# Moving the query statistics and meta-query weight transposes from TensorE to 32x32 VectorE block transposes

A Trainium2 kernel in Tile, reviewed for correctness before it was run.

## The reference

~~~python
import math
import jax, jax.numpy as jnp
from jax import lax
import numpy as np
D_MODEL = 1024
BATCH = 1
SEQ = 512
DEPTH = 2
N_META = 16
POOL_WIDTH = D_MODEL // 2
POOL_WINDOWS = (2, 4, 8, 16)
POOL_GROUPS = len(POOL_WINDOWS)
POOL_GROUP_DIM = POOL_WIDTH // POOL_GROUPS
N_HEADS = 8
QK_NOPE_DIM = 64
QK_ROPE_DIM = 32
QK_HEAD_DIM = QK_NOPE_DIM + QK_ROPE_DIM
V_HEAD_DIM = 64
MLA_WIDTH = N_HEADS * V_HEAD_DIM
KV_LORA_RANK = 256
Q_LORA_RANK = 768
ROPE_THETA = 10000.0
NORM_EPS = 1e-6
Q_BLOCK = 128
MASK_VALUE = -1e30
IN_SPLITS = (POOL_WIDTH, POOL_WIDTH, Q_LORA_RANK, KV_LORA_RANK, QK_ROPE_DIM, MLA_WIDTH, D_MODEL, D_MODEL)
D_IN = sum(IN_SPLITS)
IN_SPLIT_POINTS = tuple(int(v) for v in np.cumsum(IN_SPLITS)[:-1])
kernel_name = "hybrid_pool_mla_gated_trunk"
def rmsnorm(x, gain):
    xf = x.astype(jnp.float32)
    inv = lax.rsqrt(jnp.mean(xf * xf, axis=-1, keepdims=True) + NORM_EPS)
    return (xf * inv * gain.astype(jnp.float32)).astype(x.dtype)
def apply_rope(x, pos):
    half = x.shape[-1] // 2
    inv_freq = ROPE_THETA ** (-jnp.arange(half, dtype=jnp.float32) / half)
    ang = pos.astype(jnp.float32)[..., None] * inv_freq
    cos = jnp.cos(ang)[:, :, None, :]
    sin = jnp.sin(ang)[:, :, None, :]
    xf = x.astype(jnp.float32)
    x1, x2 = xf[..., :half], xf[..., half:]
    return jnp.concatenate([x1 * cos - x2 * sin, x2 * cos + x1 * sin], axis=-1).astype(x.dtype)
def pool_mix(u, w_group, scale):
    B, L, _ = u.shape
    ug = u.reshape(B, L, POOL_GROUPS, POOL_GROUP_DIM).astype(jnp.float32)
    csum = jnp.cumsum(ug, axis=1)
    t1 = jnp.arange(1, L + 1, dtype=jnp.float32)
    means = []
    for g, w in enumerate(POOL_WINDOWS):
        s = csum[:, :, g]
        lag = jnp.pad(s, ((0, 0), (w, 0), (0, 0)))[:, :L]
        cnt = jnp.minimum(t1, float(w))[None, :, None]
        means.append((s - lag) / cnt)
    mixed = (jnp.stack(means, axis=2) - ug).astype(u.dtype)
    y = jnp.einsum('blgc,gcd->blgd', mixed, w_group)
    return y.reshape(B, L, POOL_WIDTH) * scale
def causal_block_attention(q, k, v):
    B, L = q.shape[0], q.shape[1]
    pad_front = (-N_META) % Q_BLOCK
    pad_back = (-(L + pad_front)) % Q_BLOCK
    padw = ((0, 0), (pad_front, pad_back), (0, 0), (0, 0))
    q, k, v = jnp.pad(q, padw), jnp.pad(k, padw), jnp.pad(v, padw)
    n_blocks = q.shape[1] // Q_BLOCK
    scale = 1.0 / math.sqrt(QK_HEAD_DIM)
    outs = []
    for i in range(n_blocks):
        q0 = i * Q_BLOCK
        kend = q0 + Q_BLOCK
        s = jnp.einsum('bqhd,bkhd->bhqk', q[:, q0:kend], k[:, :kend]).astype(jnp.float32) * scale
        qi = jnp.arange(q0, kend)[:, None]
        ki = jnp.arange(kend)[None, :]
        valid = (ki <= qi) & (ki >= pad_front)
        s = jnp.where(valid, s, MASK_VALUE)
        p = jax.nn.softmax(s, axis=-1).astype(v.dtype)
        outs.append(jnp.einsum('bhqk,bkhd->bqhd', p, v[:, :kend]))
    o = jnp.concatenate(outs, axis=1)
    return o[:, pad_front:pad_front + L]
def mla(c_q_raw, c_kv_raw, k_rope_raw, pos, g_qa, g_kva, w_q_b, w_kv_b, g_qn, g_kn):
    B, L, _ = c_q_raw.shape
    c_q = rmsnorm(c_q_raw, g_qa)
    c_kv = rmsnorm(c_kv_raw, g_kva)
    q = (c_q @ w_q_b).reshape(B, L, N_HEADS, QK_HEAD_DIM)
    kv = (c_kv @ w_kv_b).reshape(B, L, N_HEADS, QK_NOPE_DIM + V_HEAD_DIM)
    k_nope, v = kv[..., :QK_NOPE_DIM], kv[..., QK_NOPE_DIM:]
    k_pe = jnp.broadcast_to(k_rope_raw[:, :, None, :], (B, L, N_HEADS, QK_ROPE_DIM))
    k = jnp.concatenate([k_nope, k_pe], axis=-1)
    q = rmsnorm(q, g_qn)
    k = rmsnorm(k, g_kn)
    q = jnp.concatenate([q[..., :QK_NOPE_DIM], apply_rope(q[..., QK_NOPE_DIM:], pos)], axis=-1)
    k = jnp.concatenate([k[..., :QK_NOPE_DIM], apply_rope(k[..., QK_NOPE_DIM:], pos)], axis=-1)
    o = causal_block_attention(q, k, v)
    return o.reshape(B, L, MLA_WIDTH)
def setup_inputs(seed: int = 0) -> dict:
    key = jax.random.key(seed)
    ks = jax.random.split(key, 18)
    f32 = jnp.float32
    def nrm(k, shape, scale):
        return jax.random.normal(k, shape, f32) * scale
    def gain(k, shape):
        return 1.0 + 0.02 * jax.random.normal(k, shape, f32)
    x = jax.random.normal(ks[0], (BATCH, SEQ, D_MODEL), f32)
    offset = jax.random.randint(ks[1], (BATCH, 1), 0, 4096, dtype=jnp.int32)
    positions = offset + jnp.arange(SEQ, dtype=jnp.int32)[None, :]
    return {
        "x": x,
        "positions": positions,
        "meta_tokens": nrm(ks[2], (N_META, D_MODEL), 1.0),
        "norm_gain": gain(ks[3], (DEPTH, D_MODEL)),
        "w_in": nrm(ks[4], (DEPTH, D_MODEL, D_IN), D_MODEL ** -0.5),
        "pool_w_group": nrm(ks[5], (DEPTH, POOL_GROUPS, POOL_GROUP_DIM, POOL_GROUP_DIM), POOL_GROUP_DIM ** -0.5),
        "pool_scale": gain(ks[6], (DEPTH, POOL_WIDTH)),
        "pool_w_up": nrm(ks[7], (DEPTH, POOL_WIDTH, D_MODEL), POOL_WIDTH ** -0.5),
        "q_a_norm_gain": gain(ks[8], (DEPTH, Q_LORA_RANK)),
        "kv_a_norm_gain": gain(ks[9], (DEPTH, KV_LORA_RANK)),
        "w_q_b": nrm(ks[10], (DEPTH, Q_LORA_RANK, N_HEADS * QK_HEAD_DIM), Q_LORA_RANK ** -0.5),
        "w_kv_b": nrm(ks[11], (DEPTH, KV_LORA_RANK, N_HEADS * (QK_NOPE_DIM + V_HEAD_DIM)), KV_LORA_RANK ** -0.5),
        "q_norm_gain": gain(ks[12], (DEPTH, QK_HEAD_DIM)),
        "k_norm_gain": gain(ks[13], (DEPTH, QK_HEAD_DIM)),
        "mla_w_up": nrm(ks[14], (DEPTH, MLA_WIDTH, D_MODEL), MLA_WIDTH ** -0.5),
        "w_out": nrm(ks[15], (DEPTH, D_MODEL, D_MODEL), (D_MODEL * 2 * DEPTH) ** -0.5),
    }
def reference(x, positions, meta_tokens, norm_gain, w_in, pool_w_group, pool_scale, pool_w_up,
              q_a_norm_gain, kv_a_norm_gain, w_q_b, w_kv_b, q_norm_gain, k_norm_gain, mla_w_up, w_out):
    B = x.shape[0]
    meta = jnp.broadcast_to(meta_tokens[None].astype(x.dtype), (B, N_META, D_MODEL))
    h_res = jnp.concatenate([meta, x], axis=1)
    meta_pos = jnp.broadcast_to(jnp.arange(N_META, dtype=jnp.int32)[None], (B, N_META))
    pos = jnp.concatenate([meta_pos, positions + N_META], axis=1)
    for l in range(DEPTH):
        h = rmsnorm(h_res, norm_gain[l])
        proj = h @ w_in[l]
        u_pool, z_pool, c_q, c_kv, k_rope, z_mla, g_pool, g_mla = jnp.split(proj, IN_SPLIT_POINTS, axis=-1)
        y_pool = (pool_mix(u_pool, pool_w_group[l], pool_scale[l]) * jax.nn.silu(z_pool)) @ pool_w_up[l]
        o_mla = mla(c_q, c_kv, k_rope, pos, q_a_norm_gain[l], kv_a_norm_gain[l], w_q_b[l], w_kv_b[l],
                    q_norm_gain[l], k_norm_gain[l])
        y_mla = (o_mla * jax.nn.silu(z_mla)) @ mla_w_up[l]
        merged = jax.nn.sigmoid(g_pool) * y_pool + jax.nn.sigmoid(g_mla) * y_mla
        h_res = h_res + merged @ w_out[l]
    return h_res[:, N_META:]
_drawn_inputs = setup_inputs
def setup_inputs(seed=0):
    import zlib
    import numpy as np
    out = dict(_drawn_inputs(seed))
    spreads = {}
    factors = {'meta_tokens': 3.559,
     'norm_gain': 8.0,
     'pool_scale': 8.0,
     'q_a_norm_gain': 8.0,
     'kv_a_norm_gain': 8.0,
     'q_norm_gain': 8.0,
     'k_norm_gain': 8.0}
    for name, (base, spread) in spreads.items():
        noise = np.random.default_rng([zlib.crc32(name.encode()), seed]).standard_normal(out[name].shape)
        drawn = base * np.exp(spread * noise) if base else spread * noise
        out[name] = __import__('jax').numpy.asarray(drawn.astype(out[name].dtype))
    for name, factor in factors.items():
        out[name] = (out[name] * factor).astype(out[name].dtype)
    return out
~~~

## The kernel before

This version passed the check below.

Parts that the change does not touch are left out, as marked.

~~~python
import math
from contextlib import ExitStack
import numpy as np
import concourse.bass as bass
import concourse.tile as tile
from concourse import mybir
from concourse._compat import with_exitstack
F32 = mybir.dt.float32
F32R = mybir.dt.float32r
BF16 = mybir.dt.bfloat16
I32 = mybir.dt.int32
AF = mybir.ActivationFunctionType
ALU = mybir.AluOpType
AX = mybir.AxisListType
AP = bass.AP
P = 128
DEPTH = 2
D = 1024
SEQ = 512
NM = 16
T = SEQ + NM
HALF = T // 2
W = 528
WU = 544
H = 8
QK = 96
EPS = 1e-6
NEG = -1e30
TWO_PI = 2.0 * math.pi
SWAP = [i ^ 16 for i in range(32)]
MAGIC = float(1.5 * 2.0 ** 23)
MT_CKV = 0
MT_U = 2
MT_ZP = 6
MT_CQ = 10
MT_GP = 16
MT_ZM = 24
MT_GM = 28
C_ID, C_MASK = 0, 128
C_IK, C_IR = 256, 272
C_KPE, C_CQ = 284, 292
C_MM, C_VBD, C_INVF, C_CNT = 300, 316, 324, 325
N_CONST = 389
G_H, G_CKV, G_CQ, G_QN, G_QR, G_KN, G_KR, G_PS = 0, 8, 10, 16, 17, 18, 19, 20
N_GAIN = 24
FILL = (2950.0, 2850.0)
RESERVE = ("gm5", "gm5")
LAG = 2000.0
SPL = 240
RET = 12500.0
WARM = 8
# ... lines 52 to 54 left out
PI_A = cut(TWO_PI, 10)
PI_B = cut(TWO_PI - PI_A, 10)
PI_C = float(np.float32(TWO_PI - PI_A - PI_B))
@with_exitstack
def trunk(ctx, tc, xT, xrow, mrow, pos, win, wkr, wqb, wkb, wvb, wgr, wpu, wmu, wout, gains, const, yT):
    nc = tc.nc
    pe, act, dve, gp, sp = nc.tensor, nc.scalar, nc.vector, nc.gpsimd, nc.sync
    cp = ctx.enter_context(tc.tile_pool(name="cp", bufs=1))
    sl = ctx.enter_context(tc.tile_pool(name="sl", bufs=1))
    wp = ctx.enter_context(tc.tile_pool(name="wp", bufs=2))
    tp = ctx.enter_context(tc.tile_pool(name="tp", bufs=2))
    sm = ctx.enter_context(tc.tile_pool(name="sm", bufs=1))
    dp = ctx.enter_context(tc.tile_pool(name="dp", bufs=1, space=bass.MemoryType.DRAM))
    pp = ctx.enter_context(tc.tile_pool(name="pp", bufs=1, space=bass.MemoryType.PSUM))
    uid = [0]
    def nm(s):
        uid[0] += 1
        return f"{s}_{uid[0]}"
    def slot(tag, dt=F32, bufs=1, w=W):
        return sl.tile([P, w], dt, tag=tag, name=nm(tag), bufs=bufs)
    def tmp(w=W):
        return tp.tile([P, w], F32, tag="tmp", name=nm("tmp"), bufs=3)
    def sqt():
        return tp.tile([P, HALF], F32, tag="sq", name=nm("sq"), bufs=14)
    def mmt():
        return pp.tile([P, 512], F32, tag="mm", name=nm("mm"), bufs=4)
    def sct():
        return pp.tile([P, 512], F32, tag="S", name=nm("S"), bufs=3)
    FULL = [(0, HALF), (HALF, T)]
    XTOK = [(NM, T)]
    cst = cp.tile([P, N_CONST], F32, name="cst")
    gn = cp.tile([P, DEPTH * N_GAIN], F32, name="gn")
    xb = cp.tile([P, 8, W], F32, name="xb")
    early = []
    def fetch(src, n, raw, eng):
        eng.dma_start(raw[:, :n], src)
        return raw
    def rawt():
        return wp.tile([P, 512], F32, tag="raw", name=nm("raw"), bufs=3)
    early.append(slot("rinv"))
    act.dma_start(early[0][:, 0:512], win[0, MT_CKV, :, 0:512])
    first = sp.dma_start(gn, gains)
    sp.dma_start(xb[:, 0, :T], xT[:, 0, :])
    early.append(fetch(win[0, MT_CKV + 1, :, 0:512], 512, rawt(), sp))
    sp.dma_start(xb[:, 1, :T], xT[:, 1, :])
    xt = [xb[:, k] for k in range(8)]
    warm = cp.tile([P, 1], F32, name="warm")
    gp.memset(warm, 0.0)
    act.activation(warm, warm, AF.Copy)
    posb = slot("u3", I32)
    ident = cst[:, C_ID:C_ID + P]
    ones = cp.tile([P, P], F32, name="ones")
    dve.memset(ones, 1.0)
    wps = pp.tile([P, 512], F32, tag="o", name="wps", bufs=1)
    for i in range(WARM):
        pe.matmul(wps[:, 0:P], ones, ones, start=True, stop=True)
    maskw = cp.tile([P, 512], BF16, name="maskw")
    gp.memset(maskw[:, :512 - P], 0.0)
    identr = cp.tile([P, P], F32R, name="identr")
    def other_loads(made):
        for k in range(2, 8):
            behind(sp.dma_start(xb[:, k, :T], xT[:, k, :]), made)
            if k in (3, 4):
                raw = rawt()
                behind(sp.dma_start(raw, win[0, MT_CKV + k - 3, :, 512:1024]), made)
                early.append(raw)
        behind(sp.dma_start(cst, const), made)
        behind(sp.dma_start(posb[:, :T], pos.partition_broadcast(P)), made)
        dve.tensor_copy(maskw[:, 512 - P:], cst[:, C_MASK:C_MASK + P])
        dve.tensor_copy(identr, ident)
    tcos = cp.tile([P, T], F32, name="tcos")
    tsin = cp.tile([P, T], F32, name="tsin")
    qhl = [[cp.tile([P, T], F32R, name=f"qhl{i}{j}") for j in range(2)] for i in range(2)]
    for j in range(2):
        gp.memset(qhl[0][j][96:128, :].bitcast(F32), 0.0)
        gp.memset(qhl[1][j][32:64, :].bitcast(F32), 0.0)
    vt = cp.tile([P, 4, H, P], F32R, name="vt")
    class Gemm:
        def __init__(self, name, src, width, evac=None, xs=None, segs=None, body=None):
            self.name, self.src, self.width, self.alloc = name, src, width, mmt
            self.evac, self.xs, self.segs, self.body = evac, xs, segs, body
            self.spare = False
    loads = [0]
    def wload(src, n, spare):
        raw = early.pop(0) if early else fetch(src, n, rawt(), sp)
        loads[0] += 1
        pool, th, tl, nb = (tp, "th", "tl", 2) if loads[0] <= 2 or spare else (wp, "whi", "wlo", 3)
        hi = pool.tile([P, W if pool is tp else 512], F32R, tag=th, name=nm("whi"), bufs=nb)
        lo = pool.tile([P, W if pool is tp else 512], F32R, tag=tl, name=nm("wlo"), bufs=nb)
        act.activation(hi[:, :n], raw[:, :n], AF.Copy)
        dve.tensor_sub(lo[:, :n], raw[:, :n], hi[:, :n].bitcast(F32))
        return hi, lo
    def mm3(out, wh, wl, xh, xl, start, stop):
        pe.matmul(out, wh, xh, start=start, stop=False)
        pe.matmul(out, wh, xl, start=False, stop=False)
        newest[0] = pe.matmul(out, wl, xh, start=False, stop=stop)
    newest = [None]
    plan = []
    done = set()
    def stream():
        flat = [(g_, c) for g_ in plan for c in range(0, g_.width, 512)]
        flat[1], flat[2] = flat[2], flat[1]
        def load(i):
            g_, c = flat[i]
            n = min(512, g_.width - c)
            return wload(g_.src[:, c:c + n], n, g_.spare)
        ahead = []
        for i in range(4):
            ahead.append(load(i))
            yield 0.0
        for i, (g_, c) in enumerate(flat):
# ... lines 166 to 171 left out
            else:
                xs = g_.xs()
                K = len(xs)
# ... lines 175 to 220 left out
    def fill_now(ns):
        end = clk[0] + ns
        while clk[0] < end and step():
            pass
    def split(hi, lo, src, a, b):
        act.activation(hi[:, a:b], src, AF.Copy)
        return dve.tensor_sub(lo[:, a:b], src, hi[:, a:b].bitcast(F32))
    def follow(ins, other):
        tc.add_manual_dep(ins.ins, other.ins.name,
                          mybir.DependencyInfo(mybir.DependencyClass.NoSync, mybir.DependencyReason.SCHED_ONLY))
    def behind(ins, other):
        tc.add_manual_dep(ins.ins, other.ins.name,
# ... lines 233 to 254 left out
    scr = dp.tile([P, 8, SEQ], F32, name="scr")
    nsr = [dp.tile([4, T], F32, name=f"nsr{l}") for l in range(DEPTH)]
    ndr = [dp.tile([3, T], F32, name=f"ndr{l}") for l in range(DEPTH)]
    ksr = [dp.tile([H, T], F32, name=f"ksr{l}") for l in range(DEPTH)]
    kdr = [dp.tile([H, T], F32, name=f"kdr{l}") for l in range(DEPTH)]
    hbuf = [(slot(f"hh{k}", F32R), slot(f"hl{k}", F32R)) for k in range(8)]
    class Layer:
# ... lines 262 to 292 left out
        def row_sums(self):
            sx = sm.tile([P, 2, 5], F32, tag="sx", name=nm("sx"))
# ... lines 295 to 314 left out
        def norm_sums(self):
# ... lines 316 to 350 left out
            C = T // 16
            parts = lambda d: d.rearrange("i (s c) -> s i c", c=C)
            fill_now(2600)
            nq = sm.tile([16, 4, C], F32, tag="nq", name=nm("nq"))
            na, nt, ny = (sm.tile([16, n, C], F32, tag=t, name=nm(t)) for t, n in (("na2", 2), ("nt2", 2), ("ny2", 3)))
            sp.dma_start(nq, parts(raw))
            dve.tensor_scalar(na[:, 0, :], nq[:, 0, :], 1.0 / D, EPS, op0=ALU.mult, op1=ALU.add)
            dve.scalar_tensor_tensor(out=na[:, 0, :], in0=nq[:, 1, :], scalar=1.0 / D, in1=na[:, 0, :],
                                     op0=ALU.mult, op1=ALU.add)
            dve.tensor_scalar(na[:, 1, :], na[:, 0, :], EPS, None, op0=ALU.mult)
            dve.tensor_scalar(ny[:, 2, :], na[:, 1, :], EPS, None, op0=ALU.mult)
            for m in range(2):
                dve.scalar_tensor_tensor(out=na[:, 1, :], in0=nq[:, 2 + m, :], scalar=1.0 / 256,
                                         in1=na[:, 1, :], op0=ALU.mult, op1=ALU.add)
            newton(ny[:, 0:2, :], na, nt)
            sp.dma_start(parts(norms), ny)
            self.inv, self.cinv = slot("rinv"), slot("q1")
            fill_now(RET / 2)
# ... lines 369 to 371 left out
            for i, d in enumerate((self.inv, self.cinv)):
                behind(sp.dma_start(d[:, 0:T], norms[i:i + 1, :].partition_broadcast(P)), newest[0])
            self.st = [sct(), sct()]
        def columns(self, i):
            c = sm.tile([P, 5], F32, tag=f"col{i}", name=nm("col"))
            row = ndr[self.l][i]
            behind(sp.dma_start(c[:, 0:4], row[NM:T].rearrange("(j p) -> p j", p=P)), newest[0])
            behind(sp.dma_start(c[:, 4:5], row[0:NM].rearrange("(a m b) -> a m b", a=1, b=1).to_broadcast([8, NM, 1])), newest[0])
            return c
        def ev_ckv(self, m):
            def ev(ps, a, b):
# ... lines 383 to 386 left out
                gc = self.g(G_CKV + m)
                act.activation(ch[:, a:b], ps, AF.Copy, scale=gc)
                dve.scalar_tensor_tensor(out=cl[:, a:b], in0=ps, scalar=gc, in1=ch[:, a:b].bitcast(F32),
                                         op0=ALU.mult, op1=ALU.subtract)
                self.csq_last = act.activation(self.csq[m][:, a:b], ps, AF.Square)
            return ev
        def kr_load(self):
            self.wk = slot("kn3")
            behind(sp.dma_start(self.wk[:, 0:256], wkr[self.l]), newest[0])
            v = self.wk[:, 0:256].rearrange("p (k m) -> p k m", k=8)
            g = gn[:, self.l * N_GAIN + G_H:self.l * N_GAIN + G_H + 8]
            gp.tensor_mul(v, v, g.unsqueeze(2).to_broadcast([P, 8, 32]))
        def kr_sums(self):
            self.kp = slot("kp")
            for a, b in FULL:
                ps = sct()
                for k in range(8):
                    g = 32 * (k % 4)
                    mm = pe.matmul(ps[g:g + 32, :b - a], self.wk[:, 32 * k:32 * k + 32], self.xt[k][:, a:b],
                                   start=k < 4, stop=k >= 4, tile_position=(0, g))
                    behind(mm, self.csq_last)
                t = self.kp[:, a:b]
                act.activation(t, ps[:, :b - a], AF.Copy)
                for g in (32, 64, 96):
                    dve.tensor_add(t[0:32, :], ps[g:g + 32, :b - a], t[0:32, :])
        def kr_rest(self, a, b):
# ... lines 413 to 415 left out
            behind(dve.tensor_mul(t, t, self.inv[:, a:b]), newest[0])
            gp.tensor_copy(t[64:96, :], t[0:32, :])
            q = sqt()
            made = act.activation(q[:, :b - a], t, AF.Square)
            self.stat(q[:, :b - a], a, b, C_KPE, made)
            act.activation(kr, t, AF.Copy, scale=self.g(G_KR))
            self.rope(t, kr, a, b)
        def stat(self, q, a, b, c, made):
            for s, (fa, fb) in enumerate(FULL):
                a0, b0 = max(a, fa), min(b, fb)
                if a0 < b0:
                    self.sq.append((s, a0 - fa, b0 - fa, q[:, a0 - a:b0 - a], c, made))
        def stat_go(self, members):
            batch, self.sq = self.sq, []
            count = [0, 0]
            assert len(batch) == 2 * members
            for k, (s, a, b, q, c, made) in enumerate(batch):
                n = count[s]
                count[s] += 1
                g = 32 * s + 64 * (n % 2)
                cuts = [(a, b, g)] if n < members - 1 else [(a, HALF // 2, g), (HALF // 2, b, g + 64)]
                for a0, b0, g in cuts:
                    mm = pe.matmul(self.st[s][g:g + H, a0:b0], cst[:, c:c + H], q[:, a0 - a:b0 - a], start=n < 2,
                                   stop=n == members - 1, tile_position=(0, g))
                    behind(mm, batch[-1][5])
        def stat_rows(self, x0):
            t = tmp()
            for s, (a, b) in enumerate(FULL):
                a = max(a, x0)
                g, o_ = 32 * s, HALF * s
                act.activation(t[0:H, a:b], self.st[s][g:g + H, a - o_:b - o_], AF.Copy)
                dve.tensor_add(t[0:H, a:b], self.st[s][g + 64:g + 64 + H, a - o_:b - o_], t[0:H, a:b])
            return t
        def k_sums(self):
            self.stat_go(5)
            sp.dma_start(ksr[self.l], self.stat_rows(0)[0:H, 0:T])
        def k_factors(self):
            flat = lambda d: d.rearrange("h (s c) -> (h s) c", c=T // 16)
            na, ny, nt = (sm.tile([P, T // 16], F32, tag=t, name=nm(t)) for t in ("ka", "ky", "kt"))
            sp.dma_start(na, flat(ksr[self.l]))
            behind(dve.tensor_scalar(na, na, 1.0 / QK, EPS, op0=ALU.mult, op1=ALU.add), newest[0])
            newton(ny, na, nt)
            sp.dma_start(flat(kdr[self.l]), ny)
            self.bcs = {}
            for h in range(2):
                self.spread_k(h)
        def rope(self, out, src, a, b):
            n = b - a
            t = tmp()
            dve.stream_shuffle(t[:, :n], src, SWAP)
            dve.tensor_mul(t[:, :n], t[:, :n], tsin[:, a:b])
            gp.tensor_mul(src, src, tcos[:, a:b])
            gp.tensor_add(out, src, t[:, :n])
        def ev_u(self, m):
            def ev(ps, a, b):
                if a == 0:
                    self.us[m] = slot(f"u{m}", w=WU)
                    if not self.last:
                        gp.memset(self.us[m][:, 0:NM], 0.0)
                dve.tensor_mul(self.us[m][:, NM + a:NM + b], ps, self.inv[:, a:b])
            return ev
        def ev_silu(self, dst, tag, m):
            def ev(ps, a, b):
                if a == self.x0:
                    dst[m] = slot(f"{tag}{m}") if tag == "u" else xb[:, m]
                d = dst[m][:, a:b]
                t = tmp()
                dve.scalar_tensor_tensor(out=d, in0=ps, scalar=0.5, in1=self.inv[:, a:b],
                                         op0=ALU.mult, op1=ALU.mult)
                act.activation(t[:, :b - a], d, AF.Tanh)
                dve.scalar_tensor_tensor(out=d, in0=t[:, :b - a], scalar=1.0, in1=d, op0=ALU.add, op1=ALU.mult)
            return ev
        def window(self, m):
            s = self.us[m]
            for e in range(m + 1):
                w = 1 << e
                if e < m:
                    a, n, v = 2 * w if not self.last else NM + 2 * w - 1, tmp(WU), 0
                else:
                    a, n, v = NM + self.x0, slot(f"q{m}") if m > 1 else tmp(), NM
                gp.tensor_tensor(out=n[:, a - v:WU - v], in0=s[:, a:WU], in1=s[:, a - w:WU - w], op=ALU.add)
                s = n
            return s
        def mix(self, m, s):
            u, x0 = self.us[m], self.x0
            f = tmp()
            dve.scalar_tensor_tensor(out=f[:, x0:T], in0=s[:, x0:T], scalar=1.0 / (2 << m),
                                     in1=u[:, NM + x0:WU], op0=ALU.mult, op1=ALU.subtract)
            if not self.last:
                dve.tensor_mul(f[:, 0:NM], s[:, 0:NM], cst[:, C_CNT + NM * m:C_CNT + NM * (m + 1)])
                dve.tensor_sub(f[:, 0:NM], f[:, 0:NM], u[:, NM:2 * NM])
            t = "tl" if m % 2 else "th"
            self.ys[m] = (slot(f"u{m}", F32R), tp.tile([P, W], F32R, tag=t, name=nm(t), bufs=2))
            split(*self.ys[m], f[:, x0:T], x0, T)
        def ev_y(self, m):
            def ev(ps, a, b):
                t = tmp()
                dve.scalar_tensor_tensor(out=t[:, :b - a], in0=ps, scalar=self.g(G_PS + m),
                                         in1=self.zps[m][:, a:b], op0=ALU.mult, op1=ALU.mult)
                split(*self.ys[m], t[:, :b - a], a, b)
            return ev
        def ev_cq(self, m):
            def ev(ps, a, b):
                if a == self.x0:
                    self.cqs[m] = (slot(f"cq{2 * m}", F32R), slot(f"cq{2 * m + 1}", F32R))
                ch, cl = self.cqs[m]
                gc = self.g(G_CQ + m)
                act.activation(ch[:, a:b], ps, AF.Copy, scale=gc)
                dve.scalar_tensor_tensor(out=cl[:, a:b], in0=ps, scalar=gc, in1=ch[:, a:b].bitcast(F32),
                                         op0=ALU.mult, op1=ALU.subtract)
                sc = math.sqrt(P / 768.0)
                if m == 0:
                    if a == self.x0:
                        self.acc = slot("racc")
                    act.activation(self.acc[:, a:b], ps, AF.Square, scale=sc)
                    return
                t = tmp()
                act.activation(t[:, :b - a], ps, AF.Square, scale=sc)
                self.acc_last = gp.tensor_add(self.acc[:, a:b], self.acc[:, a:b], t[:, :b - a])
# ... lines 535 to 541 left out
        def ev_gp(self, m):
            def ev(ps, a, b):
# ... lines 544 to 546 left out
                dve.scalar_tensor_tensor(out=self.am[m][:, a:b], in0=t[:, :b - a], scalar=1.0,
                                         in1=self.am[m][:, a:b], op0=ALU.add, op1=ALU.mult)
            return ev
        def ev_k(self, p):
            def ev(ps, a, b):
# ... lines 552 to 556 left out
                made = act.activation(q[:, :b - a], k, AF.Square)
                act.activation(k, k, AF.Copy, scale=self.g(G_KN))
                self.stat(q[:, :b - a], a, b, C_IK + 7 - 2 * p, made)
                if p == 3 and b == T:
                    after(LAG, self.k_sums)
            return ev
        def v_body(self, k, w):
# ... lines 564 to 567 left out
            self.vb = sm.tile([96, 512], F32R, tag="vb", name=nm("vb"))
            for j in range(4):
                ps = mmt()
                for k in range(2):
                    ch, cl = (t[:, NM + P * j:NM + P * (j + 1)] for t in cs[k])
# ... lines 573 to 575 left out
                pv = ps.rearrange("p (a b) -> p a b", a=H)
                act.activation(hi, pv, AF.Copy, scale=ci)
                dve.scalar_tensor_tensor(out=lo, in0=pv, scalar=ci, in1=hi.bitcast(F32),
                                         op0=ALU.mult, op1=ALU.subtract)
                yield 6 * 216
            ps = mmt()
            for k in range(2):
                r = slot("pa", F32R, bufs=2, w=416)[:, 0:4 * NM].rearrange("p (a b) -> p a b", a=4)
                for i, t in enumerate(cs[k]):
                    dve.tensor_copy(r[:, 2 * i:2 * i + 2, :],
                                    t[:, 0:NM].bitcast(F32).unsqueeze(1).to_broadcast([P, 2, NM]))
                r = r.rearrange("p a b -> p (a b)")
                pe.matmul(ps[0:64], r, wv[k][0], start=k == 0, stop=k == 1)
                newest[0] = pe.matmul(ps[0:32], r[:, 0:32], wv[k][1], start=False, stop=k == 1, skip_group_check=True)
            vf, t = tmp(), tmp()
            act.activation(t[0:32, :512], ps[32:64, :], AF.Copy)
            dve.tensor_add(t[0:32, :512], ps[0:32, :], t[0:32, :512])
            for e in range(2):
                v4 = [x[0:32, :512].rearrange("p (a e b) -> p a e b", a=4, e=2)[:, :, e, :] for x in (vf, t)]
                dve.tensor_scalar(v4[0], v4[1], self.ninv[0:32, 4:5], cst[0:32, C_VBD + e:C_VBD + e + 1],
                                  op0=ALU.mult, op1=ALU.mult)
            act.activation(self.vb[0:32, :], vf[0:32, :512], AF.Copy)
            dve.tensor_sub(self.vb[64:96, :], vf[0:32, :512], self.vb[0:32, :].bitcast(F32))
            act.activation(self.vb[32:64, :], vf[0:32, :512], AF.Copy)
            yield 6 * 216
        def q_stat(self, ps, a, b, c):
# ... lines 602 to 604 left out
                    q = sqt()
                    made = act.activation(q[:, :b0 - a0], ps[:, a0 - a:b0 - a], AF.Square)
                    self.stat(q[:, :b0 - a0], a0, b0, c, made)
        def ev_qr(self, r):
            def ev(ps, a, b):
                if a == self.x0:
                    self.qr[r] = (slot(f"q{4 + 2 * r}", F32R), slot(f"q{5 + 2 * r}", F32R))
                    self.qf[r] = slot(f"q{2 + r}")
                f = self.qf[r]
                act.activation(f[:, a:b], ps, AF.Copy, scale=self.g(G_QR))
                self.q_stat(ps, a, b, C_IR + 4 - 4 * r)
                self.rope(f[:, a:b], f[:, a:b], a, b)
                split(*self.qr[r], f[:, a:b], a, b)
            return ev
        def ev_qn(self, p):
            def ev(ps, a, b):
                if a == self.x0:
                    self.qn[p] = slot(f"q{p}")
                act.activation(self.qn[p][:, a:b], ps, AF.Copy, scale=self.g(G_QN))
                self.q_stat(ps, a, b, C_IK + 7 - 2 * p)
            return ev
        def qk_stats(self):
            fill_now(LAG + 100)
            self.stat_go(7)
            sts = self.stat_rows(self.x0)
            if self.last:
                dve.memset(sts[0:H, 0:NM], 1.0)
            fill_now(2600)
            stp = mmt()
            for j in range(4):
                pe.transpose(stp[:, H * j:H * j + H], sts[0:H, NM + P * j:NM + P * (j + 1)], ident[0:H, 0:H])
            pe.transpose(stp[0:NM, 4 * H:5 * H], sts[0:H, 0:NM], ident[0:H, 0:H])
            na, ny, nt = (sm.tile([P, 5, H], F32, tag=t, name=nm(t)) for t in ("na", "ny", "nt"))
            dve.memset(na[:, 4, :], 1.0)
            eps = self.eps.unsqueeze(2).to_broadcast([P, 5, H])
            for r, j, k in ((P, 0, 4), (NM, 4, 5)):
                dve.scalar_tensor_tensor(out=na[0:r, j:k, :], in0=stp[0:r, H * j:H * k].rearrange("p (a b) -> p a b", b=H),
                                         scalar=1.0 / QK, in1=eps[0:r, j:k, :], op0=ALU.mult, op1=ALU.add)
            newton(ny, na, nt)
            self.nqs = sm.tile([P, 5, H], F32, tag="nqs", name=nm("nqs"))
            dve.tensor_scalar(self.nqs, ny, -1.0 / math.sqrt(QK), None, op0=ALU.mult)
            fill_now(9500)
            if not self.last:
                self.smeta = sm.tile([NM, 8, NM], F32, tag="smeta", name=nm("smeta"))
        def spread_k(self, h):
            self.bcs[h] = bc = slot("bc", bufs=3)
            sp.dma_start(bc, kdr[self.l][h:h + 1, :].partition_broadcast(P))
        def prep(self, h):
            p, odd = h // 2, h % 2
            n0, r0 = (64, 0) if odd else (0, 64)
            kf = tmp()
            bc = self.bcs.pop(h)
            if h + 2 < H:
                self.spread_k(h + 2)
            made = [dve.tensor_mul(kf[n0:n0 + 64, :], self.kn[p][n0:n0 + 64, :], bc[n0:n0 + 64, :]),
                    gp.tensor_mul(kf[r0:r0 + 64, :], self.kp[r0:r0 + 64, :], bc[r0:r0 + 64, :])]
            kh, kl = slot("kh", F32R, bufs=2), slot("kl", F32R, bufs=2)
            split(kh, kl, kf[:, :T], 0, T)
            qh, ql = qhl[odd]
            x0 = self.x0
            src = self.qn[p][n0:n0 + 64, x0:T]
            made.append(act.activation(qh[n0:n0 + 64, x0:T], src, AF.Copy))
            if h == 0:
                for ins in made:
                    behind(ins, newest[0])
            dve.tensor_sub(ql[n0:n0 + 64, x0:T], src, qh[n0:n0 + 64, x0:T].bitcast(F32))
            g0 = 32 * (h % 4)
            for d, f in zip((qh, ql), self.qr[h // 4]):
                sp.dma_start(d[r0:r0 + 32, x0:T].bitcast(F32), f[g0:g0 + 32, x0:T].bitcast(F32))
            return kh, kl, qh, ql
        def head(self, h, kq, prev):
# ... lines 676 to 681 left out
            bia = sm.tile([P, 5], F32, tag="bia", name=nm("bia"), bufs=2)
            rs = sm.tile([P, 5], F32, tag="rs", name=nm("rs"), bufs=2)
# ... lines 684 to 703 left out
            if not self.last:
                mm3(sb[0:NM, 400:416], qh[:, 0:NM], ql[:, 0:NM], kh[:, 0:NM], kl[:, 0:NM], True, True)
                dve.tensor_add(self.smeta[:, h, :], sb[0:NM, 400:416], cst[0:NM, C_MM:C_MM + NM])
            top(2, 2, s2, causal(400))
            expo(1, 1, s1, pt[1])
# ... lines 709 to 719 left out
            else:
                q0 = slice(NM, NM + P)
                self.pv(prev, 1, [lambda k=k, q=q, x=x: pe.matmul(s0, q[:, q0], x[:, 0:144], start=k == 0, stop=k == 2)
                                  for k, (q, x) in enumerate(((qh, kh), (qh, kl), (ql, kh)))])
            top(3, 3, s4, causal(T - SPL))
# ... lines 725 to 731 left out
            if odd == 0:
                self.pm = sm.tile([P, 4, 32], F32, tag="pm", name=nm("pm"), bufs=2)
# ... lines 734 to 739 left out
        def pv(self, prev, part, hosts=()):
# ... lines 741 to 745 left out
            if part == 0:
                self.o = sct() if final else pp.tile([P, 512], F32, tag="o", name=nm("o"), bufs=1)
                if odd == 1:
                    self.pmr = sm.tile([P, 4, 2, 32], F32R, tag="pmr", name=nm("pmr"))
# ... lines 750 to 752 left out
            def turned(js):
                tr, c = mmt(), 0
                for j in js:
                    for i in range(j, 4):
                        pe.transpose(tr[:, c:c + P], pt[i][:, NM + P * j:NM + P * (j + 1)], ident)
                        c += P
                th = tp.tile([P, W], F32R, tag="th", name=nm("th"), bufs=2)
                tl = tp.tile([P, W], F32R, tag="tl", name=nm("tl"), bufs=2)
                return th, tl, split(th, tl, tr[:, :c], 0, c)
            def ready(t, fn):
                ins = fn()
                behind(ins, t[2])
                return ins
            def both(j, t, c):
                n = SEQ - P * j
                return pe.matmul(ops[:, P * j:512], vt[:, j, h, :], t[0][:, c:c + n], start=j == 0, stop=j == 3)
            def low(j, t, c, a=0, b=512):
                a, b = max(a, P * j), min(b, 512)
                return pe.matmul(ops[0:64, a:b], vt[:, j, h, 0:64], t[1][:, c + a - P * j:c + b - P * j],
                                 start=False, stop=j == 3, skip_group_check=True)
            def chain(*fns):
# ... lines 774 to 781 left out
            if part == (0 if final else 1):
# ... lines 783 to 791 left out
                if odd == 1:
                    tr = sct() if final else mmt()
                    for i in range(4):
                        pe.matmul(tr[0:64, P * i:P * (i + 1)], self.pmr[:, i].rearrange("p a b -> p (a b)"), identr,
                                  start=True, stop=True)
                    self.mt = slot("racc", F32R)
                    act.activation(self.mt[0:64, 0:512], tr[0:64, :], AF.Copy)
                    act.activation(self.mt[64:96, 0:512], tr[0:32, :], AF.Copy)
            if part < 2:
                return
            t = turned((2, 3))
            chain(lambda: both(2, t, 0), lambda: ready(t, lambda: both(3, t, 256)), lambda: low(3, t, 256), lambda: low(2, t, 0))
            if odd == 0:
                self.op = tmp()
            n0, m0 = (64, 0) if odd else (0, 64)
            op = self.op[n0:n0 + 64, NM:T]
            act.activation(op, ops[m0:m0 + 64, :], AF.Copy)
            dve.tensor_add(op, ops[n0:n0 + 64, :], op)
            if odd == 1:
                op = self.op
                mt = self.mt
                def part2():
                    th, m = mt, mmt()
                    pe.matmul(m, self.vb[:, P * p:P * (p + 1)], th[0:96, 0:512], start=True, stop=True)
                    self.ogs[p] = (slot(f"q{p}", F32R), slot(f"kn{p}", F32R))
                    f = op[:, NM:T]
                    dve.tensor_add(f, m, f)
                    dve.tensor_mul(f, f, self.zms[p][:, NM:T])
                    split(*self.ogs[p], f, NM, T)
                after((3 if p == 3 else 2) * LAG, part2)
        def meta_queries(self):
            smeta = self.smeta
            mxm = sm.tile([NM, 8], F32, tag="mxm", name=nm("mxm"))
            bc = lambda t: t.unsqueeze(2).to_broadcast([NM, 8, NM])
            dve.tensor_mul(smeta, smeta, bc(self.nqs[0:NM, 4, :]))
            dve.tensor_reduce(out=mxm, in_=smeta, axis=AX.X, op=ALU.min)
            dve.tensor_sub(smeta, smeta, bc(mxm))
            act.activation(smeta, smeta, AF.Exp, scale=-1.0)
            dve.tensor_reduce(out=mxm, in_=smeta, axis=AX.X, op=ALU.add)
            dve.reciprocal(mxm, mxm)
            dve.tensor_mul(smeta, smeta, bc(mxm))
            tr = mmt()
            pe.transpose(tr[:, 0:NM], smeta.rearrange("p a b -> p (a b)"), ident[0:NM, 0:NM])
            mh = sm.tile([96, 4 * NM], F32R, tag="mh", name=nm("mh"))
            for p in range(4):
                r, c = slice(32 * p, 32 * p + 32), slice(NM * p, NM * p + NM)
                act.activation(mh[0:32, c], tr[r, 0:NM], AF.Copy)
                act.activation(mh[64:96, c], tr[r, 0:NM], AF.Copy)
                dve.tensor_sub(mh[32:64, c], tr[r, 0:NM], mh[0:32, c].bitcast(F32))
            self.mo = sm.tile([P, 4 * NM], F32, tag="mo", name=nm("mo"))
            def rest():
                mo = mmt()
                for p in range(4):
                    pe.matmul(mo[:, NM * p:NM * (p + 1)], self.vb[:, P * p:P * (p + 1)], mh[:, NM * p:NM * (p + 1)],
                              start=True, stop=True)
                dve.tensor_copy(self.mo, mo[:, 0:4 * NM])
            after(2 * LAG, rest)
        def meta_out(self, p):
            f = tmp()
            dve.tensor_mul(f[:, 0:NM], self.mo[:, NM * p:NM * (p + 1)], self.zms[p][:, 0:NM])
            split(*self.ogs[p], f[:, 0:NM], 0, NM)
        def ev_gm(self, m):
            def ev(ps, a, b):
                if a == self.x0:
                    self.gms[m] = slot(f"cq{m}")
                d = self.gms[m][:, a:b]
                dve.tensor_mul(d, ps, self.inv[:, a:b])
                act.activation(d, d, AF.Tanh, scale=0.5)
            return ev
        def ev_mu(self, m):
            def ev(ps, a, b):
                if a == self.x0:
                    self.mg[m] = self.hs[m]
                t = tmp()
                dve.scalar_tensor_tensor(out=t[:, :b - a], in0=self.gms[m][:, a:b], scalar=1.0, in1=ps,
                                         op0=ALU.add, op1=ALU.mult)
                gp.tensor_add(t[:, :b - a], t[:, :b - a], self.am[m][:, a:b])
                split(*self.mg[m], t[:, :b - a], a, b)
            return ev
        def ev_o(self, m, nxt):
            def ev(ps, a, b):
                xr = tmp()
                if self.last:
                    sp.dma_start(xr[:, a:b], scr[:, m, a - NM:b - NM])
                    xn = xr
                else:
                    sp.dma_start(xr[:, a:b], xT[:, m, a:b])
                    nxt.xt[m] = xb[:, m]
                    xn = nxt.xt[m]
                dve.scalar_tensor_tensor(out=xn[:, a:b], in0=ps, scalar=0.5, in1=xr[:, a:b],
                                         op0=ALU.mult, op1=ALU.add)
                a0 = max(a, NM)
                if self.last:
                    sp.dma_start(yT[:, m, a - NM:b - NM], xn[:, a:b])
                    return
                sp.dma_start(scr[:, m, a0 - NM:b - NM], xn[:, a0:b])
                if b == T:
                    nxt.square_x(m)
            return ev
        def register(self, nxt):
            l, XS = self.l, self.XS
            wi = lambda t: win[l, t]
            hs, ys, cs = (lambda: self.hs), (lambda: self.ys), (lambda: self.cs)
            def add(name, src, width, **kw):
                plan.append(Gemm((l, name), src, width, **kw))
            for m in range(2):
                if (l, m) == (0, 1):
# ... lines 899 to 1039 left out
def arrange(x, positions, meta_tokens, norm_gain, w_in, pool_w_group, pool_scale, pool_w_up, q_a_norm_gain,
            kv_a_norm_gain, w_q_b, w_kv_b, q_norm_gain, k_norm_gain, mla_w_up, w_out):
    ca = np.ascontiguousarray
    def tiles(w, m=P):
        L, K, N = w.shape
# ... lines 1045 to 1068 left out
def kernel(**inputs):
# ... lines 1070 to 1073 left out
    args = [nc.dram_tensor(k, a.shape, mybir.dt.from_np(a.dtype), kind="ExternalInput").ap()
            for k, a in arrays.items()]
    y = nc.dram_tensor("yT", (P, 8, SEQ), F32, kind="ExternalOutput").ap()
# ... lines 1077 to 1082 left out
~~~

## The change

The change takes the small fp32 transposes off TensorE and out of the `mm` PSUM banks. The per-head query sums go into a persistent zero-filled `[32, T]` tile. VectorE transposes that tile in 32x32 blocks, and four strided scalings place the blocks in the `[128, 5, 8]` token layout before the epsilon column is added. The meta-query softmax weights are padded to 32 rows and transposed the same way, so the hi/lo split becomes three wide instructions instead of twelve narrow ones.

~~~diff
--- before.py
+++ after.py
@@ -110,8 +110,10 @@
         pe.matmul(wps[:, 0:P], ones, ones, start=True, stop=True)
     maskw = cp.tile([P, 512], BF16, name="maskw")
     gp.memset(maskw[:, :512 - P], 0.0)
     identr = cp.tile([P, P], F32R, name="identr")
+    srows = cp.tile([32, T], F32, name="srows")
+    gp.memset(srows, 0.0)
     def other_loads(made):
         for k in range(2, 8):
             behind(sp.dma_start(xb[:, k, :T], xT[:, k, :]), made)
             if k in (3, 4):
@@ -437,19 +439,18 @@
                 for a0, b0, g in cuts:
                     mm = pe.matmul(self.st[s][g:g + H, a0:b0], cst[:, c:c + H], q[:, a0 - a:b0 - a], start=n < 2,
                                    stop=n == members - 1, tile_position=(0, g))
                     behind(mm, batch[-1][5])
-        def stat_rows(self, x0):
-            t = tmp()
+        def stat_rows(self, x0, t):
             for s, (a, b) in enumerate(FULL):
                 a = max(a, x0)
                 g, o_ = 32 * s, HALF * s
                 act.activation(t[0:H, a:b], self.st[s][g:g + H, a - o_:b - o_], AF.Copy)
                 dve.tensor_add(t[0:H, a:b], self.st[s][g + 64:g + 64 + H, a - o_:b - o_], t[0:H, a:b])
             return t
         def k_sums(self):
             self.stat_go(5)
-            sp.dma_start(ksr[self.l], self.stat_rows(0)[0:H, 0:T])
+            sp.dma_start(ksr[self.l], self.stat_rows(0, tmp())[0:H, 0:T])
         def k_factors(self):
             flat = lambda d: d.rearrange("h (s c) -> (h s) c", c=T // 16)
             na, ny, nt = (sm.tile([P, T // 16], F32, tag=t, name=nm(t)) for t in ("ka", "ky", "kt"))
             sp.dma_start(na, flat(ksr[self.l]))
@@ -625,28 +626,30 @@
             return ev
         def qk_stats(self):
             fill_now(LAG + 100)
             self.stat_go(7)
-            sts = self.stat_rows(self.x0)
+            sts = self.stat_rows(self.x0, srows)
             if self.last:
                 dve.memset(sts[0:H, 0:NM], 1.0)
             fill_now(2600)
-            stp = mmt()
-            for j in range(4):
-                pe.transpose(stp[:, H * j:H * j + H], sts[0:H, NM + P * j:NM + P * (j + 1)], ident[0:H, 0:H])
-            pe.transpose(stp[0:NM, 4 * H:5 * H], sts[0:H, 0:NM], ident[0:H, 0:H])
+            stp = tmp(WU)
+            dve.transpose(stp[0:32, 0:512], sts[0:32, NM:T])
+            dve.transpose(stp[0:32, 512:544], sts[0:32, 0:32])
             na, ny, nt = (sm.tile([P, 5, H], F32, tag=t, name=nm(t)) for t in ("na", "ny", "nt"))
             dve.memset(na[:, 4, :], 1.0)
-            eps = self.eps.unsqueeze(2).to_broadcast([P, 5, H])
-            for r, j, k in ((P, 0, 4), (NM, 4, 5)):
-                dve.scalar_tensor_tensor(out=na[0:r, j:k, :], in0=stp[0:r, H * j:H * k].rearrange("p (a b) -> p a b", b=H),
-                                         scalar=1.0 / QK, in1=eps[0:r, j:k, :], op0=ALU.mult, op1=ALU.add)
+            v = stp[0:32, 0:512].rearrange("p (j c r) -> p j c r", j=4, c=4)
+            for c in range(4):
+                dve.tensor_scalar(na[32 * c:32 * c + 32, 0:4, :], v[:, :, c, 0:H], 1.0 / QK, None, op0=ALU.mult)
+            dve.tensor_scalar(na[0:NM, 4, :], stp[0:NM, 512:512 + H], 1.0 / QK, None, op0=ALU.mult)
+            dve.tensor_add(na, na, self.eps.unsqueeze(2).to_broadcast([P, 5, H]))
             newton(ny, na, nt)
             self.nqs = sm.tile([P, 5, H], F32, tag="nqs", name=nm("nqs"))
             dve.tensor_scalar(self.nqs, ny, -1.0 / math.sqrt(QK), None, op0=ALU.mult)
             fill_now(9500)
             if not self.last:
-                self.smeta = sm.tile([NM, 8, NM], F32, tag="smeta", name=nm("smeta"))
+                self.smeta32 = sm.tile([32, 8, NM], F32, tag="smeta", name=nm("smeta"))
+                self.smeta = self.smeta32[0:NM]
+                gp.memset(self.smeta32, 0.0)
         def spread_k(self, h):
             self.bcs[h] = bc = slot("bc", bufs=3)
             sp.dma_start(bc, kdr[self.l][h:h + 1, :].partition_broadcast(P))
         def prep(self, h):
@@ -829,16 +832,16 @@
             act.activation(smeta, smeta, AF.Exp, scale=-1.0)
             dve.tensor_reduce(out=mxm, in_=smeta, axis=AX.X, op=ALU.add)
             dve.reciprocal(mxm, mxm)
             dve.tensor_mul(smeta, smeta, bc(mxm))
-            tr = mmt()
-            pe.transpose(tr[:, 0:NM], smeta.rearrange("p a b -> p (a b)"), ident[0:NM, 0:NM])
+            tr = sm.tile([32, P], F32, tag="smt", name=nm("smt"))
+            dve.transpose(tr, self.smeta32.rearrange("p a b -> p (a b)"))
+            src = tr.rearrange("p (a b) -> p a b", a=4)[:, :, 0:NM]
             mh = sm.tile([96, 4 * NM], F32R, tag="mh", name=nm("mh"))
-            for p in range(4):
-                r, c = slice(32 * p, 32 * p + 32), slice(NM * p, NM * p + NM)
-                act.activation(mh[0:32, c], tr[r, 0:NM], AF.Copy)
-                act.activation(mh[64:96, c], tr[r, 0:NM], AF.Copy)
-                dve.tensor_sub(mh[32:64, c], tr[r, 0:NM], mh[0:32, c].bitcast(F32))
+            dst = mh.rearrange("p (a b) -> p a b", a=4)
+            act.activation(dst[0:32], src, AF.Copy)
+            act.activation(dst[64:96], src, AF.Copy)
+            dve.tensor_sub(dst[32:64], src, dst[0:32].bitcast(F32))
             self.mo = sm.tile([P, 4 * NM], F32, tag="mo", name=nm("mo"))
             def rest():
                 mo = mmt()
                 for p in range(4):
~~~

## The check

The check is the build for the chip, then a run in the instruction-level simulator with its race detector on. The run must end, and the outputs must be finite and agree with the reference within bounds. The ways it can end:

A. it passes
B. a data race: two accesses to the same memory (SBUF, PSUM or DRAM) that nothing orders, a PSUM bank conflict among them
C. a semaphore race: a wait that different increments can meet, or an increment or clear that is not ordered with a wait and can change what the wait sees
D. deadlock or hang: instructions wait on each other for ever, whether the build finds the cycle, the simulator stops, or the run times out
E. NaN or inf turns up in an output or on the way
F. wrong values: finite, but they differ from the reference by more than the check allows
G. a read of memory that was never written or still holds another tile's data, or an access out of bounds
H. the build refuses the kernel: no space, an operand or instruction that the hardware rules do not allow, or a check of the builder such as low-precision accumulation
I. the chip stops the program with an error

## The review, before the run

**Block layout of the query sums.** A VectorE transpose works on independent 32x32 blocks (the Trainium skill, "VectorE: DVE Perf Modes"). After `dve.transpose(stp[0:32, 0:512], sts[0:32, NM:T])`, `stp[r, 32b+h]` holds head h of token `NM+32b+r`. The consumer needs token `NM+128j+p` at `na[p, j, h]`. With p = 32c+r the block is b = 4j+c, which is what `"p (j c r) -> p j c r"` with `v[:, :, c, 0:H]` selects. Both sides are [32, 4, 8]. The meta block gives `stp[r, 512+h] = sts[h, r]`, and only rows 0:NM are taken. The columns end at 544 = WU, a width the `tmp` tag already has through `window`.

**Uninitialised reads.**
- `srows` is fully zeroed by `gp.memset(srows, 0.0)`, so rows 8 to 31 are defined.
- Layer 0 writes rows 0:8 over all columns. The last layer writes NM:T and then `dve.memset(sts[0:H, 0:NM], 1.0)`.
- `na` columns 0:4 are covered by the four 32-row pieces. Column 4 is set to 1.0 and then rows 0:NM are overwritten.

**The epsilon column.** The old code read `eps[0:16, 4]`. The new `dve.tensor_add(na, na, self.eps...)` reads column 4 on all 128 partitions. The assignment of `self.eps` is not shown, but `columns` fits it. That function fills column 4 with `to_broadcast([8, NM, 1])`, which is 8 x 16 = 128 rows. `self.ninv[0:32, 4:5]` already relies on more than 16 rows. Query statistics have seven members: four `qn`, two `qr` and apparently one `C_CQ`. So the c_q term probably enters through the sums, and `eps` is a plain column tile. Rows 16 and up become 1 + eps, which is finite and unused.

**Meta queries.** `smeta32` is zeroed on 32 rows before the heads add into rows 0:16, and Tile orders these accesses to the same tile. After the transpose, `tr[r, 32p+q] = smeta[q, 32p+r]`. Taking `[:, :, 0:NM]` of the a=4 view gives [32, 4, 16], which matches `dst` at columns `NM*p+q`. All 96 rows of `mh` are written. The `tensor_sub` now has two SBUF inputs, both starting at partition 0, so no quadrant mismatch arises. Only its output moves, to partition 32.

**Reuse and ordering.** `srows` has one buffer over two layers. Layer 1's ACT write against layer 0's VectorE read is a tracked WAR. `k_sums` still uses its own `tmp()`. `sts` no longer holds a `tmp` slot across `fill_now(2600)`, and `stp` is taken afterwards and consumed at once, so pressure on the three slots falls. Two `mmt()` allocations disappear and none are added. The removed PE instructions never set `newest[0]`, so the `behind` edges keep their targets. No PSUM tile has a new pair of users.

**Numerics.** The transpose only moves data. The multiply by 1/QK and the add of eps are now two fp32 instructions with negligible difference. The hi/lo split is unchanged.

**SBUF space, the least trusted place.** New bytes per partition are `srows` 2112 and `smt` 512, or 2624 in total. The visible tags before the change are:
- `cp`: about 49.8 kB.
- `sl`: about 117.6 kB, counting `hh/hl`, `cq0-11`, `q0-7`, `kn`, `u`, `kh/kl`, `bc`, `pa`, `kp`, `racc` and `rinv`.
- `wp`: 18.4 kB.
- `tp`: 29.8 kB.
- `sm`: about 8.1 kB.

The sum is about 223.7 kB against 229,376 B active. That already exceeds the usual 208 KiB, so the earlier passing version must reserve little or no DMA scratch. About 5.6 kB remains for hidden tags. The larger `pt` tiles, 400 and 528 columns double-buffered, need 7.4 kB, so they cannot have tags of their own. They probably sit in `cq8-11`, which `gms` leaves free. Then 2.6 kB fits, but the margin is thin and partly unseen.

**Builder rules.** The fp32 VectorE transpose has both dimensions multiples of 32 (512, 32, 128) and SBUF on both sides. Partition-shifted outputs are already used elsewhere in the kernel.

Chances: A 83, B 1, C 1, D 2, E 1, F 3, G 2, H 6, I 1.

Forecast: A

## The result

The version passed the check. It also gave the right result on a Trainium2 chip.

## An earlier try

An earlier version of this change read memory that it had not written, or went out of bounds:

~~~text
RuntimeError: Attempt to read data for sbuf tensor tmp_406_2225 (id: 353) accessed memory that's potentially conflicting with
  - tmp_341_1867 (line 76, id: 300)
~~~

From that version to this one:

~~~diff
--- before.py
+++ after.py
@@ -105,18 +105,20 @@
     ident = cst[:, C_ID:C_ID + P]
     ones = cp.tile([P, P], F32, name="ones")
     dve.memset(ones, 1.0)
     wps = pp.tile([P, 512], F32, tag="o", name="wps", bufs=1)
     for i in range(WARM):
         pe.matmul(wps[:, 0:P], ones, ones, start=True, stop=True)
     maskw = cp.tile([P, 512], BF16, name="maskw")
     gp.memset(maskw[:, :512 - P], 0.0)
     identr = cp.tile([P, P], F32R, name="identr")
+    srows = cp.tile([32, T], F32, name="srows")
+    gp.memset(srows, 0.0)
     def other_loads(made):
         for k in range(2, 8):
             behind(sp.dma_start(xb[:, k, :T], xT[:, k, :]), made)
             if k in (3, 4):
                 raw = rawt()
                 behind(sp.dma_start(raw, win[0, MT_CKV + k - 3, :, 512:1024]), made)
                 early.append(raw)
         behind(sp.dma_start(cst, const), made)
         behind(sp.dma_start(posb[:, :T], pos.partition_broadcast(P)), made)
@@ -432,29 +434,28 @@
             for k, (s, a, b, q, c, made) in enumerate(batch):
                 n = count[s]
                 count[s] += 1
                 g = 32 * s + 64 * (n % 2)
                 cuts = [(a, b, g)] if n < members - 1 else [(a, HALF // 2, g), (HALF // 2, b, g + 64)]
                 for a0, b0, g in cuts:
                     mm = pe.matmul(self.st[s][g:g + H, a0:b0], cst[:, c:c + H], q[:, a0 - a:b0 - a], start=n < 2,
                                    stop=n == members - 1, tile_position=(0, g))
                     behind(mm, batch[-1][5])
-        def stat_rows(self, x0):
-            t = tmp()
+        def stat_rows(self, x0, t):
             for s, (a, b) in enumerate(FULL):
                 a = max(a, x0)
                 g, o_ = 32 * s, HALF * s
                 act.activation(t[0:H, a:b], self.st[s][g:g + H, a - o_:b - o_], AF.Copy)
                 dve.tensor_add(t[0:H, a:b], self.st[s][g + 64:g + 64 + H, a - o_:b - o_], t[0:H, a:b])
             return t
         def k_sums(self):
             self.stat_go(5)
-            sp.dma_start(ksr[self.l], self.stat_rows(0)[0:H, 0:T])
+            sp.dma_start(ksr[self.l], self.stat_rows(0, tmp())[0:H, 0:T])
         def k_factors(self):
             flat = lambda d: d.rearrange("h (s c) -> (h s) c", c=T // 16)
             na, ny, nt = (sm.tile([P, T // 16], F32, tag=t, name=nm(t)) for t in ("ka", "ky", "kt"))
             sp.dma_start(na, flat(ksr[self.l]))
             behind(dve.tensor_scalar(na, na, 1.0 / QK, EPS, op0=ALU.mult, op1=ALU.add), newest[0])
             newton(ny, na, nt)
             sp.dma_start(flat(kdr[self.l]), ny)
             self.bcs = {}
             for h in range(2):
@@ -620,19 +621,19 @@
             def ev(ps, a, b):
                 if a == self.x0:
                     self.qn[p] = slot(f"q{p}")
                 act.activation(self.qn[p][:, a:b], ps, AF.Copy, scale=self.g(G_QN))
                 self.q_stat(ps, a, b, C_IK + 7 - 2 * p)
             return ev
         def qk_stats(self):
             fill_now(LAG + 100)
             self.stat_go(7)
-            sts = self.stat_rows(self.x0)
+            sts = self.stat_rows(self.x0, srows)
             if self.last:
                 dve.memset(sts[0:H, 0:NM], 1.0)
             fill_now(2600)
             stp = tmp(WU)
             dve.transpose(stp[0:32, 0:512], sts[0:32, NM:T])
             dve.transpose(stp[0:32, 512:544], sts[0:32, 0:32])
             na, ny, nt = (sm.tile([P, 5, H], F32, tag=t, name=nm(t)) for t in ("na", "ny", "nt"))
             dve.memset(na[:, 4, :], 1.0)
             v = stp[0:32, 0:512].rearrange("p (j c r) -> p j c r", j=4, c=4)
~~~

## Which parts matter

Each of these was run through the same check:

- the change without its part at lines 648 to 840 (from `self.smeta = sm.tile([NM, 8, NM], F32, tag="smeta", name=nm("smeta"))`) of the kernel before: passed the check

## Why

The change replaces TensorE transposes, which read only the rows they were given, with VectorE transposes. These work on independent 32x32 blocks (the Trainium skill, "VectorE: DVE Perf Modes"). The riskiest consequence is that each source is now read on 32 partitions where 8 or 16 were read before.

**Padding rows of the query sums.** `stat_rows` writes `t[0:H, a:b]`, 8 rows, and `dve.transpose(stp[0:32, 0:512], sts[0:32, NM:T])` reads 32. The earlier try took the destination from `t = tmp()`, and the simulator refused a read of `tmp_406_2225` as conflicting with `tmp_341_1867`. Rows 8 to 31 of that rotating slot had never been written by the new tile. Reading 32 rows of the new `tmp` tile, of which 8 were written, is the slip, and the shown difference between the two versions is its repair.

The final version passes `srows`, a `bufs=1` tile in `cp` whose 32 rows are set by `gp.memset(srows, 0.0)`. Nothing else writes rows 8 to 31, so they stay defined in both layers.

The padding's value, if finite, does not matter. Rows 8 to 31 become columns 8 to 31 of each block, and the consumers take only `v[:, :, c, 0:H]` and `512:512 + H`. Only definedness was missing.

**Reuse of `srows`.** Layer 1 writes it after layer 0's two transposes have read it. Both are accesses to one tile, so Tile orders them. In the last layer, `dve.memset(sts[0:H, 0:NM], 1.0)` replaces layer 0's columns.

**Block order.** Token `NM+128j+32c+r` sits in row r of block 4j+c, which is the order of `"p (j c r) -> p j c r"`. Swapping j and c would keep every shape legal and give finite wrong values (not run).

**Output width and coverage.** The two transposes fill columns 0:544 of `stp = tmp(WU)` on rows 0:32, and nothing outside that is read. In `na`, the four 32-row pieces cover columns 0:4. `dve.memset(na[:, 4, :], 1.0)` covers column 4 before rows 0:NM are replaced.

**The epsilon column.** The new `dve.tensor_add(na, na, ...)` reads column 4 of `self.eps` on all 128 rows, where the old code read 16. Its assignment is left out above. The pass shows that those rows were written.

**Meta queries.** `gp.memset(self.smeta32, 0.0)` defines rows 16 to 31 before the heads write rows 0:NM, in the same tile. After the transpose, `tr[r, 32p+q]` is `smeta[q, 32p+r]`. The `[:, :, 0:NM]` view of `src` drops the padding and matches columns `NM*p+q` of `mh`. Without that memset, the transpose would read rows 16 to 31 that this tile never wrote (not run). By the printed code the `smeta` tag is taken once, in the layer that is not the last, so those bytes would be unwritten memory and not, as in the earlier try, another tile's data.

**What the runs decide.** The earlier try settles that the padding rows need a definite owner. The version without the part at lines 648 to 840 also passed, so the query-statistics half stands alone. The full pass shows that the meta half adds no fault.

**What they do not settle.** The SBUF margin is unknown beyond the fact that the build accepted it. Whether zeroing rows 0 to 7 of `srows` is needed was not run.

## On a chip

This version gave the right result on a Trainium2 chip. One point that a simulator pass might leave open, the hang with two SBUF inputs in different quadrants (a skill page), does not arise by the code: the inputs of the new `tensor_add` and `tensor_sub` all start at partition 0. The earlier try was not shown on a chip; by the code its stale rows reach only columns that nobody reads, so a right result there would not have exposed it.

## The review in hindsight

The forecast was right. The step that decided it is the line "`srows` is fully zeroed by `gp.memset(srows, 0.0)`, so rows 8 to 31 are defined". The earlier try failed when the same 32-row read went to a `tmp` tile with 8 written rows. The review made the matching check for `smeta32`, and its block algebra for both transposes agrees with the passing runs.

The review named SBUF space as the place of least trust, partly by guessing where the hidden `pt` tiles sit. The printed lines do not let that total be finished, while the widened read could be settled from the code, so ranking H above G was not a mistake. The widened read of `srows` was treated briefly all the same: `t[0:H, a:b]` against `sts[0:32, NM:T]` is a correctness condition resting on a single memset. The inference about seven members and `self.eps` was also reasoned around lines that are left out, and it was properly hedged with "probably".

## What to carry to other kernels

When an instruction that takes any row count is replaced by one that works on 32x32 blocks, compare the rows written with the rows now read. Padding rows that a VectorE transpose reads must be written even if their results are discarded, because the simulator refuses bytes that still belong to an earlier tile. A rotating scratch tile does not define them by itself; here a dedicated tile, zeroed once, did. Check also whether anything else writes the padding and whether its values can reach a result. Then follow the block index through the rearrange with one concrete token.
